# A change to a kernel

A Trainium2 kernel in raw Bass. Each change is traced through the code before it is run; then its result is given, and at the end why.

## The inputs

From the reference program:

~~~python
D_MODEL = 1024
BATCH = 1
SEQ = 256
DEPTH = 2
CHUNK = 64
N_A_LAYERS = DEPTH // 2
N_B_LAYERS = DEPTH - N_A_LAYERS
HEAD_DIM = 64
MIX_WIDTH = D_MODEL
MEM_HEADS = 4
MEM_WIDTH = MEM_HEADS * HEAD_DIM
MIXER_WIDTH = MIX_WIDTH - MEM_WIDTH
POOL_WINDOWS = (2, 4, 8, 16)
POOL_GROUPS = len(POOL_WINDOWS)
POOL_GROUP_WIDTH = MIXER_WIDTH // POOL_GROUPS
ATTN_HEADS = MIXER_WIDTH // HEAD_DIM
KV_HEADS = 4
GQA_GROUP = ATTN_HEADS // KV_HEADS
WINDOW = 128
WINDOW_CHUNKS = WINDOW // CHUNK
ROT_DIM = HEAD_DIM // 4
ROPE_THETA = 500000.0
D_FF = ((8 * D_MODEL // 3 + 127) // 128) * 128
N_MEM = 256
EPS = 1e-6
NEG_INF = -1e30
kernel_name = 'hybrid_pool_swa_sink_yoco_encoder'
_drawn_inputs = setup_inputs
def setup_inputs(seed: int = 0) -> dict:
    key = jax.random.key(seed)
    ks = jax.random.split(key, 26)
    def nrm(k, shape, fan_in):
        return jax.random.normal(k, shape, jnp.float32) * (fan_in ** -0.5)
    def gain(k, shape):
        return 1.0 + 0.05 * jax.random.normal(k, shape, jnp.float32)
    start = jax.random.randint(ks[2], (BATCH, 1), 0, 4096, dtype=jnp.int32) * CHUNK
    positions = (start + jnp.arange(SEQ, dtype=jnp.int32)[None, :]).astype(jnp.int32)
    return {
        'x': jax.random.normal(ks[0], (BATCH, SEQ, D_MODEL), jnp.float32),
        'mem': jax.random.normal(ks[1], (BATCH, N_MEM, D_MODEL), jnp.float32),
        'positions': positions,
        'ffn1_norm': gain(ks[3], (DEPTH, D_MODEL)),
        'ffn1_w_gate_up': nrm(ks[4], (DEPTH, D_MODEL, 2 * D_FF), D_MODEL),
        'ffn1_w_down': nrm(ks[5], (DEPTH, D_FF, D_MODEL), D_FF),
        'mix_norm': gain(ks[6], (DEPTH, D_MODEL)),
        'w_in': nrm(ks[7], (DEPTH, D_MODEL, MIX_WIDTH), D_MODEL),
        'w_out': nrm(ks[8], (DEPTH, MIX_WIDTH, D_MODEL), MIX_WIDTH),
        'pool_w': nrm(ks[9], (N_A_LAYERS, POOL_GROUPS, POOL_GROUP_WIDTH, POOL_GROUP_WIDTH), POOL_GROUP_WIDTH),
        'pool_scale': gain(ks[10], (N_A_LAYERS, MIXER_WIDTH)),
        'attn_q_norm': gain(ks[11], (N_B_LAYERS, HEAD_DIM)),
        'attn_sinks': 0.5 * jax.random.normal(ks[12], (N_B_LAYERS, ATTN_HEADS), jnp.float32),
        'kv_norm': gain(ks[13], (D_MODEL,)),
        'w_kv': nrm(ks[14], (D_MODEL, 2 * KV_HEADS * HEAD_DIM), D_MODEL),
        'k_norm': gain(ks[15], (HEAD_DIM,)),
        'mem_norm': gain(ks[16], (DEPTH, D_MODEL)),
        'w_mem_kv': nrm(ks[17], (DEPTH, D_MODEL, 2 * MEM_WIDTH), D_MODEL),
        'mem_q_norm': gain(ks[18], (DEPTH, HEAD_DIM)),
        'mem_k_norm': gain(ks[19], (DEPTH, HEAD_DIM)),
        'ffn2_norm': gain(ks[20], (DEPTH, D_MODEL)),
        'ffn2_w_gate_up': nrm(ks[21], (DEPTH, D_MODEL, 2 * D_FF), D_MODEL),
        'ffn2_w_down': nrm(ks[22], (DEPTH, D_FF, D_MODEL), D_FF),
    }
def setup_inputs(seed=0):
    import zlib
    import numpy as np
    out = dict(_drawn_inputs(seed))
    spreads = {}
    factors = {'attn_q_norm': 8.0,
     'attn_sinks': 8.0,
     'kv_norm': 7.912,
     'k_norm': 8.0,
     'mem_norm': 8.0,
     'mem_q_norm': 8.0,
     'mem_k_norm': 8.0}
    for name, (base, spread) in spreads.items():
        noise = np.random.default_rng([zlib.crc32(name.encode()), seed]).standard_normal(out[name].shape)
        drawn = base * np.exp(spread * noise) if base else spread * noise
        out[name] = __import__('jax').numpy.asarray(drawn.astype(out[name].dtype))
    for name, factor in factors.items():
        out[name] = (out[name] * factor).astype(out[name].dtype)
    return out
~~~

## The kernel

This version passes the check below. Parts that the changes do not touch are left out, as marked.

~~~python
from contextlib import ExitStack
import numpy as np
import concourse.bass as bass
from concourse import mybir
F32 = mybir.dt.float32
F32R = mybir.dt.float32r
I32 = mybir.dt.int32
ALU = mybir.AluOpType
ACT = mybir.ActivationFunctionType
AX = mybir.AxisListType
P = 128
D = 1024
S = 256
NT = S // P
KC = D // P
FF = ((8 * D // 3 + 127) // 128) * 128
FB = 256
STEPS = FF // FB
# ... lines 19 to 26 left out
GC = GW // 2
# ... lines 28 to 31 left out
EPS = 1e-6
# ... lines 33 to 44 stand in the diff
    return float(a), float(b), float(2 * np.pi - a - b)
STAGES = [("ffn0", 0), ("mkv0", 2), ("z0b", 2), ("z0a", 2), ("out0", 4), ("ffn1", 0), ("kv", 2),
          ("ffn2", 0), ("z1a", 2), ("mkv1", 2), ("z1b", 2), ("out1", 4), ("ffn3", 0)]
COLUMN_HALF = {"mkv0": 0, "mkv1": 0, "kv": 0, "z0a": 0, "z0b": 1, "z1a": 0, "z1b": 1}
def weight_slots():
    used = [0] * SLOTS
    base = 0
    units = {}
# ... lines 53 to 70 left out
UNIT = weight_slots()
# ... lines 72 to 75 left out
FOLLOWING = {name: after for (name, _), (after, _) in zip(STAGES, STAGES[1:] + [(None, 0)])}
GAIN_ROWS = [("ffn1_norm", 0, 2), ("mem_norm", 2, 2), ("mix_norm", 4, 2), ("ffn2_norm", 6, 2), ("kv_norm", 8, 1)]
GAINS = 9
FIRST_GAINS = 2
# ... lines 80 to 90 left out
HEADTS = [("mq0", 7, 1), ("mk0", 6, 0), ("k1", 6, 2), ("mk1", 1, 3)]
QUERIES = [(0, 0), (0, 1), (1, 0), (1, 1)]
QUERY_BANK = (6, 7, 1, 3)
ROUNDS = [("mem", 0, 0, MEMH, 2 * P), ("mem", 1, 0, MEMH, 2 * P),
          ("band", 0, 0, 8, P), ("band", 1, 0, 8, P), ("band", 0, 8, 4, P), ("mem", 0, 0, MEMH, 2 * P),
          ("band", 1, 8, 4, P), ("mem", 1, 0, MEMH, 2 * P)]
# ... lines 97 to 103 stand in the diff
def shape_constants():
    ident = np.eye(P, dtype=np.float32)
# ... lines 106 to 123 left out
def encoder_kernel(nc, a, out):
    with ExitStack() as ctx:
        def sb(name, shape, dt=F32):
            return ctx.enter_context(nc.sbuf_tensor(name, shape, dt))
        def sem(name):
            return ctx.enter_context(nc.semaphore(name))
        ps = ctx.enter_context(nc.psum_tensor("ps", [P, 8, 512], F32))
        w_raw = [sb(f"w_raw{s}", [P, 4, 512]) for s in range(SLOTS)]
        w_hi = [sb(f"w_hi{s}", [P, 4, 512], F32R) for s in range(SLOTS)]
        w_lo = [sb(f"w_lo{s}", [P, 4, 512], F32R) for s in range(SLOTS)]
        h = sb("h", [P, NT, D])
# ... lines 135 to 144 stand in the diff
        endT_lo = sb("endT_lo", [P, 2, NT, P], F32R)
        kv_sb = sb("kv_sb", [P, NT, 512])
# ... lines 147 to 155 left out
        qT = shared[:, 0:8 * S].rearrange("p (n t) -> p n t", n=8)
        probs = sb("probs", [P, 2, SOFT])
# ... lines 158 to 163 stand in the diff
        v_mixed = sb("v_mixed", [P, KVH * HD])
# ... lines 165 to 187 left out
        gain_col = sb("gain_col", [P, GAINS * KC])
# ... lines 189 to 192 left out
        gains_landed = [sem(f"gains_landed{g}") for g in range(2)]
        gains_turned = sem("gains_turned")
        gains_ready = sem("gains_ready")
# ... lines 196 to 200 left out
        first_x_lo = [sem(f"first_x_lo{t}") for t in range(NT)]
# ... lines 202 to 205 left out
        lo_ready = [sem(f"lo_ready{s}") for s in range(SLOTS)]
        weights_used = [sem(f"weights_used{s}") for s in range(SLOTS)]
        row_summed = sem("row_summed")
        row_scaled = sem("row_scaled")
# ... lines 210 to 212 left out
        split_lo = [[sem(f"split_lo{t}{b}") for b in range(2)] for t in range(NT)]
# ... lines 214 to 220 stand in the diff
        h_ready = [[sem(f"h_ready{t}{b}") for b in range(2)] for t in range(NT)]
        mkv_done = sem("mkv_done")
        mkv_ready = sem("mkv_ready")
        kv_done = sem("kv_done")
        kv_ready = sem("kv_ready")
# ... lines 226 to 258 left out
        def product_done(eng, t, first_done, count, unit):
            if t == 0:
                eng.wait_ge(first_done, count)
            else:
                all_used(eng, unit)
# ... lines 264 to 278 left out
        def split_no(name):
            return SPLITS.index(name) + 1
# ... lines 281 to 294 left out
        def row_scale(name, t):
            c = SUMS.index(name) * NT + t
            return row_rs[:, c:c + 1]
        def row_scaled_no(name, t):
            return SUMS.index(name) * NT + t + 1
# ... lines 300 to 305 left out
            return QUERIES.index((n, t)) + 1
# ... lines 307 to 313 stand in the diff
            kind, t, h0, nh, width = ROUNDS[r]
            return [(w * (nh // 2) + q, w, q, 2 * q + w) for w in range(2) for q in range(nh // 2)]
        def score_view(r):
            kind, t, h0, nh, width = ROUNDS[r]
            bank = ROUND_BANK[r]
# ... lines 319 to 512 left out
        def _(act):
# ... lines 514 to 550 left out
            def split(name, t, b):
                if name in SCALES:
                    act.wait_ge(scaled[t][b], scale_no(name, t, b))
                    src = scaled_view(t, b)
                else:
                    act.wait_ge(turned[t][b], turn_no(name))
# ... lines 557 to 576 stand in the diff
                    first_x_hi[0] if part == 0 else split_hi[0][0], 1)
            def split_gained(part):
                if part == 0:
                    act.wait_ge(first_turned[1], 1)
                else:
                    act.wait_ge(turned[1][0], turn_no("H0"))
                for kk in range(2):
                    k = 2 * part + kk
                    ins = nc.scalar.activation(tr_hi["main"][:, k, P:S], first_turned_view(1, part)[:, kk, :], ACT.Copy,
                                               scale=first_gain(k))
                ins.then_inc(first_x_hi[1] if part == 0 else split_hi[1][0], 1)
            def ffn(f, norm, after, behind=None):
# ... lines 589 to 637 stand in the diff
                    split(into, 0, 0)
                    row_sum(after, 0)
# ... lines 640 to 643 left out
            def head_copy(y):
                name, bank, g = HEADTS[y]
# ... lines 646 to 697 left out
            act.dma_start(ident[:, :], a["c_ident"]).then_inc(ident_landed, 16)
            act.dma_start(gain_rows[0], a["ffn1_norm"].rearrange("l (k p) -> (l k) p", p=P)).then_inc(gains_landed[0], 16)
            act.wait_ge(ones_ready, 1)
            nc.scalar.activation(table_scratch[:, :], table_scratch[:, :], ACT.Silu)
# ... lines 702 to 719 stand in the diff
# ... lines 720 to 765 left out
            split("H45", 0, 0)
            split("H45", 0, 1)
# ... lines 768 to 773 stand in the diff
# ... lines 774 to 807 left out
        def _(dve):
# ... lines 809 to 827 left out
            def low_first(k):
                s, _ = UNIT["ffn0", k // 4]
                if k % 2:
                    dve.wait_ge(hi_ready[s], k % 4 // 2 + 1)
                else:
                    dve.wait_ge(first_hi, k // 2 + 1)
                nc.vector.tensor_tensor(w_lo[s][:, k % 4, :], w_raw[s][:, k % 4, :], w_hi[s][:, k % 4, :].bitcast(F32),
                                        ALU.subtract).then_inc(lo_ready[s] if k % 2 else first_lo, 1)
            def low_unit(name, m, halves=(0, 1)):
                low(name, UNIT[name, m], unit_part(name, m)[1], halves)
            def scale(name, t, b):
                g = SPLIT_GAIN[name] * KC + 4 * b
                dve.wait_ge(turned[t][b], turn_no(name))
                if name == "H45":
                    dve.wait_ge(split_lo[t][b], split_no("K45"))
                    dve.wait_ge(split_hi[t][b], split_no("K45"))
                nc.vector.tensor_tensor(scaled_view(t, b), turned_view(name, t, b),
                                        gain_col[:, g:g + 4].unsqueeze(2).to_broadcast([P, 4, P]),
                                        ALU.mult).then_inc(scaled[t][b], 1)
            def split(name, t, b):
                dest = SPLIT_INTO.get(name, "main")
                hi = tr_hi[dest][:, 4 * b:4 * b + 4, t * P:(t + 1) * P]
                lo = tr_lo[dest][:, 4 * b:4 * b + 4, t * P:(t + 1) * P]
                dve.wait_ge(split_hi[t][b], split_no(name))
                nc.vector.tensor_tensor(lo, scaled_view(t, b) if name in SCALES else turned_view(name, t, b),
                                        hi.bitcast(F32), ALU.subtract).then_inc(split_lo[t][b], 1)
# ... lines 854 to 867 left out
                nc.vector.tensor_tensor(tr_lo["main"][:, first_half(part), 0:P], scaled_view(0, 0)[:, first_half(part), :],
                                        tr_hi["main"][:, first_half(part), 0:P].bitcast(F32), ALU.subtract).then_inc(
                    first_x_lo[0] if part == 0 else split_lo[0][0], 1)
            def split_gained(part):
                if part == 0:
                    dve.wait_ge(first_x_hi[1], 1)
                else:
                    dve.wait_ge(split_hi[1][0], split_no("H0"))
                for kk in range(2):
                    k = 2 * part + kk
                    ins = nc.vector.scalar_tensor_tensor(
                        out=tr_lo["main"][:, k, P:S], in0=first_turned_view(1, part)[:, kk, :], scalar=first_gain(k),
                        in1=tr_hi["main"][:, k, P:S].bitcast(F32), op0=ALU.mult, op1=ALU.subtract)
                ins.then_inc(first_x_lo[1] if part == 0 else split_lo[1][0], 1)
# ... lines 882 to 903 stand in the diff
            def ffn(f, norm, after, behind=None):
                name = f"ffn{f}"
# ... lines 906 to 965 stand in the diff
                split(into, 1, 0)
                split(into, 1, 1)
            def kv_copy(dst, done, ready, base, name, norm, bank, t):
                product_done(dve, t, done, base // NT + 1, UNIT[name, 1])
                dve.wait_ge(row_scaled, row_scaled_no(norm, t))
                nc.vector.tensor_scalar(dst[:, t, :], ps[:, bank + t, :], row_scale(norm, t), None,
                                        ALU.mult).then_inc(ready, 1)
# ... lines 973 to 1074 left out
            def output(r):
# ... lines 1076 to 1078 left out
                nc.vector.tensor_tensor(
# ... lines 1080 to 1082 left out
                    ALU.mult).then_inc(o_ready, 1)
            def split_out(name, l, after):
                r = SUM_STAGES.index(f"out{l}")
# ... lines 1086 to 1113 stand in the diff
            split_first(1)
# ... lines 1115 to 1125 stand in the diff
            def pool_output(t):
                for g in range(GROUPS):
                    dve.wait_ge(pool_y_done, t + 1)
                    nc.vector.scalar_tensor_tensor(
# ... lines 1130 to 1132 left out
                        op0=ALU.mult, op1=ALU.mult).then_inc(pool_y_ready, 1)
# ... lines 1134 to 1158 left out
            split("Y0", 1, 1)
            low_unit("out0", 2)
# ... lines 1161 to 1179 stand in the diff
                nc.vector.tensor_copy(v_mixed[CHUNK:P, :], kv_sb[CHUNK:P, 0, 256:512]).then_inc(mixed_ready, 1)
# ... lines 1181 to 1235 left out
        def _(pe):
# ... lines 1237 to 1241 left out
            def turn_first(t, part):
                pe.wait_ge(first_x_landed[t] if part == 0 else x_landed[t][0], 16)
                for kk in range(2):
                    k = 2 * part + kk
                    mm = pe.transpose(first_turned_view(t, part)[:, kk, :], h[:, t, k * P:(k + 1) * P], ident[:, :])
                mm.then_inc(first_turned[t] if part == 0 else turned[t][0], 1)
            def turn_h(name, t, b):
                if name == "H0":
                    pe.wait_ge(x_landed[t][b], 16)
                else:
                    pe.wait_ge(h_ready[t][b], STEP_OF[name])
                turn(name, h, t, b)
# ... lines 1254 to 1296 stand in the diff
                pe.matmul(dst, x_hi, wl, start=False, stop=False)
                return pe.matmul(dst, x_lo, wh, start=False, stop=stop)
            def product(units, turn, t, dst, src, split_name, wait_src, hook=None, chunks=range(KC)):
                for k in chunks:
                    s, c = units[k // 4]
                    kk = k % 4
                    if hook is not None:
                        hook(k)
                    if wait_src and kk == 0:
                        pe.wait_ge(split_lo[t][k // 4], split_no(split_name))
                    if t == 0 and kk % 2 == 0:
                        pe.wait_ge(lo_ready[s], (c + turn) * 2 + (kk // 2 + 1))
# ... lines 1309 to 1313 left out
            def projection(name, src, split_name, bank, done, t, hook=None):
                mm = product((UNIT[name, 0], UNIT[name, 1]), 0, t, ps[:, bank, :], src, split_name, True, hook)
                if t == 0:
                    mm.then_inc(done, 1)
            def late_tile(name):
                def hook(k):
                    if k == 2:
                        turn_h(name, 1, 0)
                    elif k == 4:
                        turn_h(name, 1, 1)
                return hook
            def ffn(f, norm, after, first_hook=None):
# ... lines 1326 to 1344 stand in the diff
                        pe.wait_ge(actT_lo_ready, c0 + c + 1)
                    pe.wait_ge(lo_ready[s], (used + c) * 2 + (fc + 1))
                    for t in range(NT):
                        xh, xl = actT_hi[:, fc, t, :], actT_lo[:, fc, t, :]
                        wh = [w_hi[s][:, 2 * fc + n, :] for n in range(2)]
                        wl = [w_lo[s][:, 2 * fc + n, :] for n in range(2)]
# ... lines 1351 to 1358 left out
                def end_bank(t, n):
                    s, used = UNIT[name, "end"]
                    for fc in range(2):
                        if (t, n) == (0, 0):
                            pe.wait_ge(lo_ready[s], used * 2 + (fc + 1))
                        mm = three(ps[:, SUM_BANK + 2 * t + n, :], endT_hi[:, fc, t, :], endT_lo[:, fc, t, :],
                                   w_hi[s][:, 2 * fc + n, :], w_lo[s][:, 2 * fc + n, :], False, fc == 1)
                        if (t, n) == (1, 1):
                            mm.then_inc(weights_used[s], 1)
                    if (t, n) != (1, 1):
                        mm.then_inc(sum_done, 1)
# ... lines 1370 to 1410 stand in the diff
                end_bank(0, 1)
                if after is None:
# ... lines 1413 to 1516 left out
            def out_ends(l, after, first=None, second=None):
# ... lines 1518 to 1527 left out
                out_part(l, 1, 0, 1, third)
# ... lines 1529 to 1535 stand in the diff
            def keep_warm(n):
                for _ in range(n):
# ... lines 1538 to 1540 left out
            pe.wait_ge(gains_landed[0], 16)
# ... lines 1542 to 1549 stand in the diff
            z0b = ("z0b", "main", "H2")
# ... lines 1551 to 1586 left out
            pe.wait_ge(split_lo[0][1], split_no("Y0"))
            out_part(0, 0, 1, 0)
            out_part(0, 1, 0, 0)
            pe.wait_ge(split_lo[1][1], split_no("Y0"))
# ... lines 1591 to 1598 stand in the diff
                if k == 6:
# ... lines 1600 to 1708 left out
~~~

## The check

Each version is built for the chip and then run in the instruction-level simulator with its race detector on. The run must end, and the outputs must be finite and agree with the reference within bounds. A version can fail by a data race, a semaphore race, a deadlock, NaN or inf, wrong values, a read of memory that it has not written, or a refusal by the build. The simulator fills memory that was never written with NaN and refuses most reads of bytes that still belong to an earlier tile.

## Change 1, to the kernel above

~~~diff
--- before.py
+++ after.py
@@ -33,12 +33,14 @@
 NEG_INF = -1e30
 SM_SCALE = HD ** -0.5
 SLOTS = 3
-WARM_PRODUCTS = (7, 3)
+WARM_PRODUCTS = (7, 4)
 MAGIC = 1.5 * 2.0 ** 23
 SUM_BANK = 0
 GU_BANK = 4
 TR_BANK = 6
-FIRST_BANKS = ((SUM_BANK, TR_BANK + 1), (SUM_BANK + 2, SUM_BANK + 3))
+FIRST_BANKS = ((SUM_BANK, SUM_BANK + 1), (SUM_BANK + 2, SUM_BANK + 3))
+RS_BANK = SUM_BANK + 1
+KV_BANK = GU_BANK + 2
 def two_pi_parts():
     a = np.floor(2 * np.pi * 2 ** 9) / 2 ** 9
     b = np.floor((2 * np.pi - a) * 2 ** 22) / 2 ** 22
@@ -97,7 +99,7 @@
 LAYER_ROUNDS = [(0, 2), (2, 8)]
 Z_ORDER = [(0, 1), (0, 0), (1, 0), (1, 1)]
 ROUND_BANK = (6, 4, 4, 6, 4, 6, 4, 6)
-Y_BANK = {("Y0", 0, 0): 0, ("Y0", 0, 1): 1, ("Y0", 1, 0): 2, ("Y0", 1, 1): 3,
+TURN_BANK = {("H0", 0, 1): 0, ("H0", 1, 1): 2, ("Y0", 0, 0): 0, ("Y0", 0, 1): 1, ("Y0", 1, 0): 2, ("Y0", 1, 1): 3,
           ("Y1", 0, 0): 0, ("Y1", 0, 1): 3, ("Y1", 1, 0): 2, ("Y1", 1, 1): 7}
 SMALL_LOADS = 23
 SOFT = 1024
@@ -135,10 +137,12 @@
         z = sb("z", [P, NT, D])
         ycat = sb("ycat", [P, NT, D])
         twice_keys = ycat[:, :, 0:KVH * 2 * HD].rearrange("p t (n w d) -> p t n w d", n=KVH, w=2)
-        tr_hi = {n: sb(f"{n}T_hi", [P, KC, S], F32R) for n in ("main", "side", "y")}
-        tr_lo = {n: sb(f"{n}T_lo", [P, KC, S], F32R) for n in ("main", "side", "y")}
-        silu_g = sb("silu_g", [P, NT, FB])
-        act_f = sb("act_f", [P, NT, FB])
+        both = sb("mainT", [P, KC, 2, S], F32R)
+        tr_hi = {n: sb(f"{n}T_hi", [P, KC, S], F32R) for n in ("side", "y")}
+        tr_lo = {n: sb(f"{n}T_lo", [P, KC, S], F32R) for n in ("side", "y")}
+        tr_hi["main"], tr_lo["main"] = both[:, :, 0, :], both[:, :, 1, :]
+        gate_up_f = sb("gate_up_f", [P, 2, 2, S])
+        silu_g, act_f = gate_up_f[:, 0, :, :], gate_up_f[:, 1, :, :]
         actT_hi = sb("actT_hi", [P, 2, NT, P], F32R)
         actT_lo = sb("actT_lo", [P, 2, NT, P], F32R)
         endT_hi = sb("endT_hi", [P, 2, NT, P], F32R)
@@ -158,6 +162,7 @@
         pT = sb("pT", [P, 2, SOFT])
         gain_rows = [pT[0:FIRST_GAINS * KC, 0, 0:P], pT[0:(GAINS - FIRST_GAINS) * KC, 0, P:2 * P]]
         squares = probs[:, 1, :]
+        rs_rows = pT[:, 1, 0:S]
         pooledT = [kv_sb[0:GC, :, :].rearrange("p t n -> p (t n)").rearrange("p (c t) -> p c t", c=8),
                    kT[0:GC, :, :].rearrange("p h t -> p (h t)").rearrange("p (c t) -> p c t", c=8)]
         ident = sb("ident", [P, P])
@@ -214,7 +219,12 @@
         gu_done = sem("gu_done")
         silu_ready = sem("silu_ready")
         act_ready = sem("act_ready")
-        act_turned = sem("act_turned")
+        parts_copied = sem("parts_copied")
+        gate_summed = sem("gate_summed")
+        up_summed = sem("up_summed")
+        gate_ready = sem("gate_ready")
+        rs_turned = sem("rs_turned")
+        rs_ready = sem("rs_ready")
         actT_hi_ready = sem("actT_hi_ready")
         actT_lo_ready = sem("actT_lo_ready")
         sum_done = sem("sum_done")
@@ -307,7 +317,7 @@
         def head_no(name):
             return HEADSUMS.index(name) + 1
         def turn_bank(name, t, b):
-            return TR_BANK + 1 if name == "M" else Y_BANK.get((name, t, b), SUM_BANK + 2 * t + b)
+            return TURN_BANK.get((name, t, b), SUM_BANK + 2 * t + b)
         def turned_view(name, t, b):
             return ps[:, turn_bank(name, t, b), :].rearrange("p (k t) -> p k t", k=4)
         def slots(r):
@@ -557,20 +567,29 @@
                     src = turned_view(name, t, b)
                 nc.scalar.copy(tr_hi[SPLIT_INTO.get(name, "main")][:, 4 * b:4 * b + 4, t * P:(t + 1) * P],
                                src).then_inc(split_hi[t][b], 1)
-            def silu(f, c, t, norm):
-                s, used = UNIT[f"ffn{f}", "gate"][1]
-                if t == 0:
+            def parts(f, c, fb):
+                if fb == 0:
                     act.wait_ge(gu_done, f * STEPS + c + 1)
                 else:
+                    s, used = UNIT[f"ffn{f}", "gate"][1]
                     act.wait_ge(weights_used[s], (used + c) * 2 + 2)
-                if isinstance(c, int) and c == 0:
-                    act.wait_ge(row_scaled, row_scaled_no(norm, t))
-                nc.scalar.activation(silu_g[:, t, :], ps[:, GU_BANK + t, 0:FB], ACT.Silu,
-                                     scale=row_scale(norm, t)).then_inc(silu_ready, 1)
-            def actT_high(e):
-                act.wait_ge(act_turned, e + 1)
+                if not isinstance(c, int) or c > 0:
+                    act.wait_ge(actT_lo_ready, f * STEPS + c)
+                nc.scalar.copy(gate_up_f[:, :, fb, :],
+                               ps[:, GU_BANK + 2 * fb:GU_BANK + 2 * fb + 2, S:2 * S]).then_inc(parts_copied, 1)
+            def silu(f, c, fb):
+                act.wait_ge(gate_ready, (f * STEPS + c) * 2 + (fb + 1))
+                nc.scalar.activation(silu_g[:, fb, :], silu_g[:, fb, :], ACT.Silu).then_inc(silu_ready, 1)
+            def scale_rows(f):
+                act.wait_ge(rs_turned, f + 1)
+                nc.scalar.copy(rs_rows, ps[:, RS_BANK, 0:S]).then_inc(rs_ready, 1)
+            def actT_high(f, c):
+                s, used = UNIT[f"ffn{f}", "down"]
+                act.wait_ge(act_ready, (f * STEPS + c) * 2 + 2)
+                if not isinstance(c, int) or c > 0:
+                    act.wait_ge(weights_used[s], (used + c) * 2)
                 nc.scalar.copy(actT_hi[:, :, :, :].rearrange("p c t n -> p (c t n)"),
-                               ps[:, TR_BANK, :]).then_inc(actT_hi_ready, 1)
+                               act_f[:, :, :].rearrange("p c n -> p (c n)")).then_inc(actT_hi_ready, 1)
             def split_first(part):
                 act.wait_ge(first_scaled, part + 1)
                 nc.scalar.copy(tr_hi["main"][:, first_half(part), 0:P], scaled_view(0, 0)[:, first_half(part), :]).then_inc(
@@ -589,49 +608,62 @@
                 name = f"ffn{f}"
                 gate = UNIT[name, "gate"]
                 e0 = f * STEPS
-                def step(c, first=False, mem=False):
-                    if not first:
-                        high(name, UNIT[name, "down"], None, turn=c - 1)
-                    if first and f == 0:
-                        high(name, gate[0], 0, (0,), turn=c + 1)
-                    silu(f, c, 0, norm)
-                    if first and f == 0:
-                        high(name, gate[0], 0, (1,), turn=c + 1)
-                    if not first:
-                        actT_high(e0 + c - 1)
+                def first_step():
+                    if f == 0:
+                        high(name, gate[0], 0, (0,), turn=1)
+                    scale_rows(f)
+                    if f == 0:
+                        act.wait_ge(gains_turned, 2)
+                        nc.scalar.copy(gain_col[:, FIRST_GAINS * KC:GAINS * KC],
+                                       ps[:, RS_BANK, S:S + (GAINS - FIRST_GAINS) * KC]).then_inc(gains_ready, 1)
+                    parts(f, 0, 0)
+                    silu(f, 0, 0)
+                    high(name, gate[0], 0, (1,) if f == 0 else (0, 1), turn=1)
+                    high(name, gate[1], 1, (0,), turn=1)
+                    if f == 0:
+                        parts(f, 0, 1)
+                        silu(f, 0, 1)
+                    high(name, gate[1], 1, (1,), turn=1)
+                    if f > 0:
+                        parts(f, 0, 1)
+                        silu(f, 0, 1)
+                def step(c, mem=False):
+                    actT_high(f, c - 1)
+                    high(name, UNIT[name, "down"], None, turn=c - 1)
+                    parts(f, c, 0)
+                    silu(f, c, 0)
                     if mem:
                         split("M", 0, 0)
-                    if not first or f > 0:
-                        high(name, gate[0], 0, turn=c + 1)
-                    silu(f, c, 1, norm)
+                        split("M", 0, 1)
+                    high(name, gate[0], 0, turn=c + 1)
                     if mem:
-                        split("M", 0, 1)
-                    high(name, gate[1], 1, turn=c + 1)
-                    if mem:
-                        act.wait_ge(gains_turned, 2)
-                        nc.scalar.copy(gain_col[:, FIRST_GAINS * KC:GAINS * KC],
-                                       ps[:, TR_BANK, 0:(GAINS - FIRST_GAINS) * KC]).then_inc(gains_ready, 1)
                         split("M", 1, 0)
                         split("M", 1, 1)
+                    high(name, gate[1], 1, turn=c + 1)
+                    parts(f, c, 1)
+                    silu(f, c, 1)
+                    if mem:
                         row_sum("M", 0)
                         row_sum("M", 1)
-                step(0, first=True)
+                first_step()
                 step(1, mem=f == 0)
                 if behind is not None:
                     behind()
                 with act.Fori(2, STEPS - 1) as i:
                     step(i)
                 last = STEPS - 1
+                actT_high(f, last - 1)
                 high(name, UNIT[name, "down"], None, turn=last - 1)
-                silu(f, last, 0, norm)
-                actT_high(e0 + last - 1)
+                parts(f, last, 0)
+                silu(f, last, 0)
                 high(name, UNIT[name, "end"], None)
-                silu(f, last, 1, norm)
                 if FOLLOWING[name] is not None:
                     high_unit(FOLLOWING[name], 0)
-                act.wait_ge(act_turned, e0 + last + 1)
+                parts(f, last, 1)
+                silu(f, last, 1)
+                act.wait_ge(act_ready, (e0 + last) * 2 + 2)
                 nc.scalar.copy(endT_hi[:, :, :, :].rearrange("p c t n -> p (c t n)"),
-                               ps[:, TR_BANK + 1, :]).then_inc(actT_hi_ready, 1)
+                               act_f[:, :, :].rearrange("p c n -> p (c n)")).then_inc(actT_hi_ready, 1)
                 if FOLLOWING[name] is not None:
                     high_unit(FOLLOWING[name], 1)
                     into = "K45" if after == "H45" else after
@@ -702,18 +734,19 @@
             act.wait_ge(gains_turned, 1)
             nc.scalar.copy(gain_col[:, 0:FIRST_GAINS * KC], ps[:, TR_BANK, 0:FIRST_GAINS * KC]).then_inc(gains_ready, 1)
             high_first(0)
+            act.wait_ge(gains_ready, 1)
+            split_gained(0)
             split_first(0)
-            split_gained(0)
             high_first(1)
             split_gained(1)
             split_first(1)
             high_first(2)
             high_first(3)
+            split("H0", 0, 1)
             high_first(4)
-            split("H0", 0, 1)
-            row_sum("H0", 0)
             high_first(5)
             split("H0", 1, 1)
+            row_sum("H0", 0)
             high_first(6)
             high_first(7)
             row_sum("H0", 1)
@@ -768,6 +801,11 @@
             high_unit("ffn2", 1)
             split("H45", 1, 0)
             split("H45", 1, 1)
+            for t in range(NT):
+                product_done(act, t, kv_done, 1, UNIT["kv", 1])
+                act.wait_ge(row_scaled, row_scaled_no("H45", t))
+                nc.scalar.activation(kv_sb[:, t, :], ps[:, KV_BANK + t, :], ACT.Copy,
+                                     scale=row_scale("H45", t)).then_inc(kv_ready, 1)
             ffn(2, "H45", "H7")
             high_unit("mkv1", 0)
             head_copy(2)
@@ -882,22 +920,35 @@
             def scaled_split(name, t, b):
                 scale(name, t, b)
                 split(name, t, b)
-            def gated(f, c, t, norm, turned_before):
-                dve.wait_ge(silu_ready, (f * STEPS + c) * 2 + (t + 1))
-                if turned_before is not None:
-                    dve.wait_ge(act_turned, turned_before)
+            def sums(f, c, fb):
+                bank = GU_BANK + 2 * fb
+                n = (f * STEPS + c) * 2 + (fb + 1)
+                dve.wait_ge(parts_copied, n)
+                nc.vector.tensor_tensor(silu_g[:, fb, :], ps[:, bank, 0:S], silu_g[:, fb, :],
+                                        ALU.add).then_inc(gate_summed, 1)
+                nc.vector.tensor_tensor(act_f[:, fb, :], ps[:, bank + 1, 0:S], act_f[:, fb, :],
+                                        ALU.add).then_inc(up_summed, 1)
                 if isinstance(c, int) and c == 0:
+                    dve.wait_ge(rs_ready, f + 1)
+                dve.wait_ge(gate_summed, n)
+                nc.vector.tensor_tensor(silu_g[:, fb, :], silu_g[:, fb, :], rs_rows, ALU.mult).then_inc(gate_ready, 1)
+            def gated(f, c, fb):
+                dve.wait_ge(silu_ready, (f * STEPS + c) * 2 + (fb + 1))
+                nc.vector.scalar_tensor_tensor(out=act_f[:, fb, :], in0=act_f[:, fb, :], scalar=0.5,
+                                               in1=silu_g[:, fb, :], op0=ALU.mult, op1=ALU.mult).then_inc(act_ready, 1)
+            def act_low(dst, e):
+                dve.wait_ge(actT_hi_ready, e + 1)
+                hi = actT_hi if dst is actT_lo else endT_hi
+                nc.vector.tensor_tensor(dst[:, :, :, :].rearrange("p c t n -> p (c t n)"),
+                                        act_f[:, :, :].rearrange("p c n -> p (c n)"),
+                                        hi[:, :, :, :].rearrange("p c t n -> p (c t n)").bitcast(F32),
+                                        ALU.subtract).then_inc(actT_lo_ready, 1)
+            def residual(r, norm, t, b):
+                sum_of(dve, r, t, b)
+                weight = 1.0
+                if norm is not None:
                     dve.wait_ge(row_scaled, row_scaled_no(norm, t))
-                nc.vector.scalar_tensor_tensor(out=act_f[:, t, :], in0=ps[:, GU_BANK + t, FB:2 * FB],
-                                               scalar=row_scale(norm, t), in1=silu_g[:, t, :],
-                                               op0=ALU.mult, op1=ALU.mult).then_inc(act_ready, 1)
-            def actT_low(e):
-                dve.wait_ge(actT_hi_ready, e + 1)
-                nc.vector.tensor_tensor(actT_lo[:, :, :, :].rearrange("p c t n -> p (c t n)"), ps[:, TR_BANK, :],
-                                        actT_hi[:, :, :, :].rearrange("p c t n -> p (c t n)").bitcast(F32),
-                                        ALU.subtract).then_inc(actT_lo_ready, 1)
-            def residual(r, weight, t, b):
-                sum_of(dve, r, t, b)
+                    weight = row_scale(norm, t)
                 part = h[:, t, b * 512:(b + 1) * 512]
                 nc.vector.scalar_tensor_tensor(out=part, in0=ps[:, SUM_BANK + 2 * t + b, :], scalar=weight, in1=part,
                                                op0=ALU.mult, op1=ALU.add).then_inc(h_ready[t][b], 1)
@@ -906,60 +957,74 @@
                 gate = UNIT[name, "gate"]
                 r = SUM_STAGES.index(name)
                 e0 = f * STEPS
-                def step(c, first=False, mem=False):
-                    if not first:
-                        low(name, UNIT[name, "down"], None, turn=c - 1)
-                    if first and f == 0:
-                        low(name, gate[0], 0, (0,), turn=c + 1)
-                    gated(f, c, 0, norm, None if first else e0 + c)
-                    if first and f == 0:
-                        low(name, gate[0], 0, (1,), turn=c + 1)
-                    if not first:
-                        actT_low(e0 + c - 1)
+                def first_step():
+                    if f == 0:
+                        low(name, gate[0], 0, (0,), turn=1)
+                    sums(f, 0, 0)
+                    if f == 0:
+                        low(name, gate[0], 0, (1,), turn=1)
+                    gated(f, 0, 0)
+                    if f == 0:
+                        sums(f, 0, 1)
+                        low(name, gate[1], 1, (0,), turn=1)
+                        gated(f, 0, 1)
+                        low(name, gate[1], 1, (1,), turn=1)
+                    else:
+                        low(name, gate[0], 0, turn=1)
+                        low(name, gate[1], 1, (0,), turn=1)
+                        sums(f, 0, 1)
+                        low(name, gate[1], 1, (1,), turn=1)
+                        gated(f, 0, 1)
+                def step(c, mem=False):
+                    act_low(actT_lo, e0 + c - 1)
+                    low(name, UNIT[name, "down"], None, turn=c - 1)
+                    sums(f, c, 0)
+                    gated(f, c, 0)
                     if mem:
                         split("M", 0, 0)
-                    if not first or f > 0:
-                        low(name, gate[0], 0, turn=c + 1)
-                    gated(f, c, 1, norm, None)
-                    if mem:
                         split("M", 0, 1)
-                    low(name, gate[1], 1, turn=c + 1)
+                    low(name, gate[0], 0, turn=c + 1)
                     if mem:
                         split("M", 1, 0)
                         split("M", 1, 1)
-                step(0, first=True)
+                    low(name, gate[1], 1, (0,), turn=c + 1)
+                    sums(f, c, 1)
+                    low(name, gate[1], 1, (1,), turn=c + 1)
+                    gated(f, c, 1)
+                first_step()
                 step(1, mem=f == 0)
                 if behind is not None:
                     behind()
                 with dve.Fori(2, STEPS - 1) as i:
                     step(i)
                 last = STEPS - 1
+                act_low(actT_lo, e0 + last - 1)
                 low(name, UNIT[name, "down"], None, turn=last - 1)
-                gated(f, last, 0, norm, e0 + last)
-                actT_low(e0 + last - 1)
+                sums(f, last, 0)
+                gated(f, last, 0)
                 low(name, UNIT[name, "end"], None)
-                gated(f, last, 1, norm, None)
-                if FOLLOWING[name] is not None:
-                    low_unit(FOLLOWING[name], 0)
-                dve.wait_ge(actT_hi_ready, e0 + last + 1)
-                nc.vector.tensor_tensor(endT_lo[:, :, :, :].rearrange("p c t n -> p (c t n)"), ps[:, TR_BANK + 1, :],
-                                        endT_hi[:, :, :, :].rearrange("p c t n -> p (c t n)").bitcast(F32),
-                                        ALU.subtract).then_inc(actT_lo_ready, 1)
+                sums(f, last, 1)
+                if after is not None:
+                    low_unit(FOLLOWING[name], 0, (0,))
+                gated(f, last, 1)
+                if after is not None:
+                    low_unit(FOLLOWING[name], 0, (1,))
+                act_low(endT_lo, e0 + last)
                 if after is None:
                     for t in range(NT):
-                        residual(r, 0.5, t, 0)
-                        residual(r, 0.5, t, 1)
+                        residual(r, norm, t, 0)
+                        residual(r, norm, t, 1)
                     return
                 into = "K45" if after == "H45" else after
                 low_unit(FOLLOWING[name], 1, (0,))
-                residual(r, 0.5, 0, 0)
-                residual(r, 0.5, 0, 1)
+                residual(r, norm, 0, 0)
+                residual(r, norm, 0, 1)
                 scale(into, 0, 0)
                 split(into, 0, 0)
                 low_unit(FOLLOWING[name], 1, (1,))
-                residual(r, 0.5, 1, 0)
+                residual(r, norm, 1, 0)
                 scale(into, 0, 1)
-                residual(r, 0.5, 1, 1)
+                residual(r, norm, 1, 1)
                 split(into, 0, 1)
                 scale(into, 1, 0)
                 scale(into, 1, 1)
@@ -1086,28 +1151,29 @@
                 low_unit(name, 0, (0,))
                 if l == 1:
                     probs_copy(7)
-                residual(r, 1.0, 0, 0)
+                residual(r, None, 0, 0)
                 if l == 1:
                     output(7)
                 low_unit(name, 0, (1,))
                 if l == 1:
                     split("Y1", 1, 1)
-                residual(r, 1.0, 0, 1)
+                residual(r, None, 0, 1)
                 scaled_split(after, 0, 0)
                 scale(after, 0, 1)
-                residual(r, 1.0, 1, 0)
+                residual(r, None, 1, 0)
+                low_unit(name, 1, (0,))
+                scale(after, 1, 0)
+                residual(r, None, 1, 1)
+                split(after, 1, 0)
+                scale(after, 1, 1)
                 split(after, 0, 1)
-                low_unit(name, 1, (0,))
-                residual(r, 1.0, 1, 1)
-                scale(after, 1, 0)
+                split(after, 1, 1)
                 low_unit(name, 1, (1,))
-                split(after, 1, 0)
-                scaled_split(after, 1, 1)
             dve.wait_ge(gains_ready, 1)
             scale_first(0)
             low_first(0)
+            split_gained(0)
             split_first(0)
-            split_gained(0)
             low_first(1)
             scale_first(1)
             split_gained(1)
@@ -1115,11 +1181,11 @@
             low_first(2)
             low_first(3)
             scale("H0", 0, 1)
-            low_first(4)
             split("H0", 0, 1)
             scale("H0", 1, 1)
+            low_first(4)
+            split("H0", 1, 1)
             low_first(5)
-            split("H0", 1, 1)
             low_first(6)
             low_first(7)
             ffn(0, "H0", "H2")
@@ -1161,19 +1227,18 @@
             low_unit("out0", 3)
             split_out("ffn1", 0, "H3")
             ffn(1, "H3", "H45", rope_tables)
-            low_unit("ffn2", 0)
-            kv = (kv_sb, kv_done, kv_ready, 0, "kv", "H45", GU_BANK)
-            kv_copy(*kv, 0)
             scale("H45", 0, 0)
             scale("H45", 0, 1)
+            low_unit("ffn2", 0, (0,))
             split("H45", 0, 0)
             split("H45", 0, 1)
-            kv_copy(*kv, 1)
-            low_unit("ffn2", 1)
             scale("H45", 1, 0)
+            low_unit("ffn2", 0, (1,))
+            split("H45", 1, 0)
             scale("H45", 1, 1)
-            split("H45", 1, 0)
+            low_unit("ffn2", 1, (0,))
             split("H45", 1, 1)
+            low_unit("ffn2", 1, (1,))
             def keys():
                 dve.wait_ge(kv_ready, NT)
                 nc.vector.tensor_copy(v_mixed[0:CHUNK, :], kv_sb[0:CHUNK, 1, 256:512]).then_inc(mixed_ready, 1)
@@ -1254,43 +1319,62 @@
             def turn_mem(t, b):
                 if (t, b) == (0, 0):
                     pe.wait_ge(mem_landed, 16)
-                else:
-                    last = 2 * t + b - 1
-                    pe.wait_ge(split_lo[last // 2][last % 2], split_no("M"))
+                elif (t, b) == (0, 1):
+                    pe.wait_ge(rs_ready, 1)
+                    pe.wait_ge(gains_ready, 2)
                 turn("M", ycat, t, b)
-            def first_piece(k, t):
+            def turn_scales(f, norm):
+                pe.wait_ge(row_scaled, row_scaled_no(norm, NT - 1))
+                for t in range(NT):
+                    mm = pe.transpose(ps[:, RS_BANK, t * P:(t + 1) * P], row_scale(norm, t).to_broadcast([P, P]), ident[:, :])
+                mm.then_inc(rs_turned, 1)
+            def gate_products(units, k, fb, tile, start, stop):
+                s, _ = units[k // 4]
+                tokens = slice(0, S) if tile is None else slice(tile * P, (tile + 1) * P)
+                for j in range(2):
+                    dst = ps[:, GU_BANK + 2 * fb + j, :].rearrange("p (c t) -> p c t", c=2)
+                    cols = slice(j * FB + fb * P, j * FB + (fb + 1) * P)
+                    wh, wl = w_hi[s][:, k % 4, cols], w_lo[s][:, k % 4, cols]
+                    if not stop:
+                        pe.matmul(dst[:, :, tokens], wh, both[:, k, :, tokens], start=start, stop=False)
+                    mm = pe.matmul(dst[:, 0, tokens], wl, both[:, k, 0, tokens], start=False, stop=False)
+                    if stop:
+                        mm = pe.matmul(dst[:, :, tokens], wh, both[:, k, :, tokens], start=False, stop=True)
+                return mm
+            def first_piece(k, fb):
                 s, _ = UNIT["ffn0", k // 4]
-                kk = k % 4
-                if k == 0:
-                    pe.wait_ge(first_x_lo[t], 1)
-                elif k in (2, 4):
-                    pe.wait_ge(split_lo[t][k // 4], split_no("H0"))
-                if t == 0:
+                if fb == 0:
+                    for t in range(NT):
+                        if k == 0:
+                            pe.wait_ge(first_x_lo[t], 1)
+                        elif k in (2, 4):
+                            pe.wait_ge(split_lo[t][k // 4], split_no("H0"))
                     if k % 2:
-                        pe.wait_ge(lo_ready[s], kk // 2 + 1)
+                        pe.wait_ge(lo_ready[s], k % 4 // 2 + 1)
                     else:
                         pe.wait_ge(first_lo, k // 2 + 1)
-                mm = three(ps[:, GU_BANK + t, :], tr_hi["main"][:, k, t * P:(t + 1) * P], tr_lo["main"][:, k, t * P:(t + 1) * P],
-                           w_hi[s][:, kk, :], w_lo[s][:, kk, :], k == 0, k == KC - 1)
-                if t == 1 and kk % 2 == 1:
+                mm = gate_products(UNIT["ffn0", "gate"], k, fb, None, k == 0, k == KC - 1)
+                if fb == 1 and k % 2 == 1:
                     mm.then_inc(weights_used[s], 1)
-                if t == 0 and k == KC - 1:
+                if fb == 0 and k == KC - 1:
                     mm.then_inc(gu_done, 1)
             def first_step():
-                first_piece(0, 0)
                 turn_first(0, 1)
                 turn_first(1, 1)
-                first_piece(0, 1)
-                first_piece(1, 0)
-                first_piece(1, 1)
-                turn_h("H0", 0, 1)
-                first_piece(2, 0)
-                first_piece(2, 1)
-                turn_h("H0", 1, 1)
-                first_piece(3, 0)
-                for k in range(4, KC):
+                for k in range(KC - 2):
                     first_piece(k, 0)
-                    first_piece(k - 1, 1)
+                    first_piece(k, 1)
+                    if k == 1:
+                        turn_h("H0", 0, 1)
+                    elif k == 2:
+                        turn_h("H0", 1, 1)
+                first_piece(KC - 2, 0)
+                turn_scales(0, "H0")
+                pe.wait_ge(gains_landed[1], 16 * (len(GAIN_ROWS) - 1))
+                pe.transpose(ps[:, RS_BANK, S:S + (GAINS - FIRST_GAINS) * KC], gain_rows[1],
+                             ident[0:(GAINS - FIRST_GAINS) * KC, 0:(GAINS - FIRST_GAINS) * KC]).then_inc(gains_turned, 1)
+                first_piece(KC - 1, 0)
+                first_piece(KC - 2, 1)
                 first_piece(KC - 1, 1)
             def three(dst, x_hi, x_lo, wh, wl, start, stop):
                 pe.matmul(dst, x_hi, wh, start=start, stop=False)
@@ -1326,19 +1410,38 @@
                 name = f"ffn{f}"
                 gate = UNIT[name, "gate"]
                 c0 = f * STEPS
-                def gate_up(c, t, first=False, hook=None):
-                    if not first or f > 0:
-                        pe.wait_ge(act_ready, (c0 + c) * 2 + (t - 1))
-                    mm = product(gate, c, t, ps[:, GU_BANK + t, :], "main", norm, first, hook)
-                    if t == 0:
+                def gate_up(c, fb, hook=None):
+                    if not isinstance(c, int) or c > 0:
+                        pe.wait_ge(up_summed, (c0 + c) * 2 + (fb - 1))
+                    for k in range(KC):
+                        s, used = gate[k // 4]
+                        if hook is not None:
+                            hook(k)
+                        if fb == 0 and k % 2 == 0:
+                            pe.wait_ge(lo_ready[s], (used + c) * 2 + (k % 4 // 2 + 1))
+                        mm = gate_products(gate, k, fb, None, k == 0, k == KC - 1)
+                        if fb == 1 and k % 2 == 1:
+                            mm.then_inc(weights_used[s], 1)
+                    if fb == 0:
                         mm.then_inc(gu_done, 1)
-                def turn_act(c, bank):
-                    pe.wait_ge(act_ready, (c0 + c) * 2 + 2)
-                    for fc in range(2):
-                        for t in range(NT):
-                            mm = pe.transpose(ps[:, bank, (fc * NT + t) * P:(fc * NT + t + 1) * P],
-                                              act_f[:, t, fc * P:(fc + 1) * P], ident[:, :])
-                    mm.then_inc(act_turned, 1)
+                def first_gate_up(hook):
+                    for t in range(NT):
+                        pe.wait_ge(split_lo[t][0], split_no(norm))
+                        for k in range(KC // 2):
+                            s, used = gate[0]
+                            if t == 0 and k % 2 == 0:
+                                pe.wait_ge(lo_ready[s], used * 2 + (k // 2 + 1))
+                            if t == 0 and hook is not None:
+                                hook(k)
+                            gate_products(gate, k, 0, t, k == 0, False)
+                    for t in range(NT):
+                        pe.wait_ge(split_lo[t][1], split_no(norm))
+                    for k in range(KC // 2, KC):
+                        s, used = gate[1]
+                        if k % 2 == 0:
+                            pe.wait_ge(lo_ready[s], used * 2 + (k % 4 // 2 + 1))
+                        mm = gate_products(gate, k, 0, None, False, k == KC - 1)
+                    mm.then_inc(gu_done, 1)
                 def down(c, fc, first=False):
                     s, used = UNIT[name, "down"]
                     if fc == 0:
@@ -1370,41 +1473,35 @@
                 if f == 0:
                     first_step()
                 else:
-                    if name == "ffn2":
-                        pe.wait_ge(kv_ready, 1)
-                    gate_up(0, 0, first=True, hook=first_hook)
+                    first_gate_up(first_hook)
                     if name == "ffn2":
                         pe.wait_ge(kv_ready, NT)
-                    gate_up(0, 1, first=True)
+                    turn_scales(f, norm)
+                    gate_up(0, 1)
+                def memory_turns(k):
+                    if k == 4:
+                        turn_mem(1, 0)
+                        turn_mem(1, 1)
                 gate_up(1, 0)
-                turn_act(0, TR_BANK)
                 if f == 0:
                     turn_mem(0, 0)
-                gate_up(1, 1)
+                    turn_mem(0, 1)
+                gate_up(1, 1, memory_turns if f == 0 else None)
                 if f == 0:
-                    turn_mem(0, 1)
+                    for t in range(NT):
+                        for b in range(2):
+                            pe.wait_ge(split_lo[t][b], split_no("M"))
                 down(0, 0, first=True)
-                if f == 0:
-                    turn_mem(1, 0)
-                    pe.wait_ge(gains_landed[1], 16 * (len(GAIN_ROWS) - 1))
-                    pe.transpose(ps[:, TR_BANK, 0:(GAINS - FIRST_GAINS) * KC], gain_rows[1],
-                                 ident[0:(GAINS - FIRST_GAINS) * KC, 0:(GAINS - FIRST_GAINS) * KC]).then_inc(gains_turned, 1)
                 down(0, 1)
-                if f == 0:
-                    turn_mem(1, 1)
-                    pe.wait_ge(gains_ready, 2)
                 last = STEPS - 1
                 with pe.Fori(2, last) as i:
                     gate_up(i, 0)
-                    turn_act(i - 1, TR_BANK)
                     gate_up(i, 1)
                     down(i - 1, 0)
                     down(i - 1, 1)
                 gate_up(last, 0)
-                turn_act(last - 1, TR_BANK)
                 gate_up(last, 1)
                 down(last - 1, 0)
-                turn_act(last, TR_BANK + 1)
                 down(last - 1, 1)
                 pe.wait_ge(actT_lo_ready, c0 + last + 1)
                 end_bank(0, 0)
@@ -1529,7 +1626,7 @@
                 out_part(l, 1, 1, 1, fourth)
             def end_tile(name):
                 def hook(k):
-                    if k == 4:
+                    if k == 3:
                         turn_h(name, 1, 1)
                 return hook
             pe.wait_ge(warm_ready, 1)
@@ -1542,8 +1639,8 @@
             pe.transpose(ps[:, TR_BANK, 0:FIRST_GAINS * KC], gain_rows[0],
                          ident[0:FIRST_GAINS * KC, 0:FIRST_GAINS * KC]).then_inc(gains_turned, 1)
             turn_first(0, 0)
+            turn_first(1, 0)
             keep_warm(WARM_PRODUCTS[1])
-            turn_first(1, 0)
             ffn(0, "H0", "H2")
             projection("mkv0", "side", "M", GU_BANK, mkv_done, 0, late_tile("H2"))
             projection("mkv0", "side", "M", GU_BANK + 1, mkv_done, 1)
@@ -1591,8 +1688,8 @@
             out_part(0, 1, 1, 0)
             out_ends(0, "H3")
             ffn(1, "H3", "H45", end_tile("H3"))
-            projection("kv", "y", "K45", GU_BANK, kv_done, 0, late_tile("H45"))
-            projection("kv", "y", "K45", GU_BANK + 1, kv_done, 1)
+            projection("kv", "y", "K45", KV_BANK, kv_done, 0, late_tile("H45"))
+            projection("kv", "y", "K45", KV_BANK + 1, kv_done, 1)
             ffn(2, "H45", "H7")
             def late_and_keys(k):
                 late_tile("H7")(k)
~~~

### Trace

1. The hunks in order.
   - Constants: `FIRST_BANKS` becomes (0,1),(2,3). `RS_BANK` is 1, `KV_BANK` is 6, and `TURN_BANK` adds H0 at banks 0 and 2.
   - Buffers: `both` interleaves the hi and lo of "main". `gate_up_f` holds `silu_g` and `act_f`, and `rs_rows` lies in `pT[:, 1, 0:256]`.
   - Semaphores: `act_turned` goes; `parts_copied`, `gate_summed`, `up_summed`, `gate_ready`, `rs_turned` and `rs_ready` come.
   - `turn_bank`: "M" moves from bank 7 to banks 0 to 3.
   - ScalarE: `parts`, `silu`, `scale_rows`, `actT_high`, `first_step`, `step`, start order, kv copy.
   - VectorE: `sums`, `gated`, `act_low`, `residual` with a row scale, split order.
   - TensorE: `turn_scales`, `gate_products`, `first_piece`, `gate_up`, `first_gate_up`, memory turns, `end_tile` at k 3, warm-up order, kv at banks 6 and 7.

2. Does reusing bank 0 for H0 (0,1) overwrite the first turned piece? `turn_h("H0", 0, 1)` comes after `first_piece(1, ...)`. TensorE has by then passed `first_x_lo[0]` ≥ 1 at k = 0, incremented by `split_first(0)`, which VectorE issues after `scale_first(0)`. Bank 2 is similar: `first_x_lo[1]` comes from VectorE's `split_gained(0)`, which waited for ScalarE's `first_x_hi[1]`. Both reads are finished before the overwrite.

3. `RS_BANK` is also bank 1, where `turn_first(0, 1)` writes. `first_piece(2, 0)` waits on `split_lo[0][0]`, so that data has been consumed before `turn_scales` after `first_piece(6, 0)`. The row scales are [P,1] broadcast to [P,P] as the data operand; the transpose puts each token's scale along the free axis in every partition. This is the layout that `rs_rows` needs in `sums`.

4. `turn_scales` ends with `.then_inc(rs_turned, 1)`. ScalarE's `scale_rows(0)` then reads `ps[:, 1, 0:256]`. TensorE goes on to wait `gains_landed[1]` and transposes into `ps[:, 1, 256:312]`. Does anything hold that transpose until the read ends? TensorE first awaits `rs_ready` in `turn_mem(0, 1)`, which is later. The bytes are disjoint, but the bank and the partitions are shared. The Trainium skill's PSUM page says that a TensorE write and a ScalarE read of one bank and quadrant collide even at disjoint columns. The printed code does not order the pair; an overlap depends on timing and on whether the check looks at banks here.

5. The memory turns: (0,0) goes to bank 0 and (0,1) to bank 1 after `rs_ready` ≥ 1 and `gains_ready` ≥ 2; (1,0) and (1,1) go to banks 2 and 3. `down(0, 0, first=True)` starts the sums in banks 0 to 3 only after four waits on `split_lo[t][b]` for "M". Those accumulators are safe from the turns.

6. The normal gate accumulation, k = 0 to 7, `tile` None. At k = 0 the first matmul has `start=True` and covers dst columns 0:512: wh·x_hi in 0:256, wh·x_lo in 256:512. The second adds wl·x_hi to 0:256. The middle pieces accumulate, and k = 7 does wl first and ends with wh at `stop=True`. `parts` copies 256:512, and `sums` adds 0:256. The three products are complete. Each of the two j values has its own bank: 4 and 5 for fb 0, 6 and 7 for fb 1.

7. Buffer recycling, c = 1: `parts(f, 1, 0)` waits `actT_lo_ready` ≥ f·STEPS+1, after `act_low` of step 0 has read `act_f`. VectorE's `gated` came before that, so `silu_g` is also free. A middle trip c = 5 waits for f·STEPS+5, and the last trip has the same form. `actT_high(f, 0)` needs `act_ready` ≥ f·STEPS·2+2, which is both feature blocks. For PSUM, `gate_up(c, fb)` waits `up_summed` ≥ (c0+c)·2+fb−1: at c = 1, fb = 0 that is one sum of step 0, so banks 4 and 5 have been read. `parts_copied` orders ScalarE's read of a bank before VectorE's.

8. The kv product uses banks 6 and 7, ScalarE copies them, and ffn2 writes 4 and 5 first. `kv_ready` ≥ NT stands before `gate_up(0, 1)`, so banks 6 and 7 are free by then.

9. Now `first_gate_up`, used for f = 1, 2 and 3. It runs `for t in range(NT)`, `for k in range(KC // 2)`, `gate_products(gate, k, 0, t, k == 0, False)`. The output is `dst[:, :, tokens]`. With t = 0, `tokens` is 0:128, giving bank columns 0:128 and 256:384. With t = 1, it is 128:256, giving 128:256 and 384:512. Both tiles write the same banks, 4 and 5.

10. Are two starts in one bank harmless here because their columns differ? The t = 0 pass has `start=True` at k = 0 and then accumulates k = 1, 2, 3, leaving the partial sums of contraction rows 0 to 511 for token tile 0. The t = 1 pass has `start=True` again at k = 0, into the same bank and all four quadrants. The PSUM page of the Trainium skill states that such a matmul clears the written-bits of the whole 2 KiB bank, not only of its own columns. The data of tile 0 stays, but its bits are now clear.

11. During t = 1, k = 0 to 3 set bits only on columns 128:256 and 384:512. Then the joint loop runs k = 4 to 7 with `tile` None and `start=False`. At k = 4, `pe.matmul(dst[:, :, tokens], wh, both[:, k, :, tokens], start=start, stop=False)` covers all 512 columns. Columns 128:256 and 384:512 have the bit set and add. Columns 0:128 and 256:384 have it clear and overwrite. The k = 0 to 3 contributions of tile 0 are lost, and k = 5 to 7 add onto the remnant. No later line restores them.

12. What is lost: in ffn1, ffn2 and ffn3, step 0, feature block 0, the gate and up of tokens 0 to 127 hold only half of their contraction. That is 128 of FF = 2816 features. On a chip the values would stay finite and pass through silu, the down product and the residual. 128/2816 is about 4.5 % of the hidden features, each mostly wrong, so the branch output of half the tokens moves by roughly a tenth or more in relative size. A kernel splitting the gate, up and down products into three float32r terms aims far finer than that.

13. ffn0 is not touched: `first_piece` calls `gate_products` with `tile` None, so there is one start per bank. `gate_up(0, 1)` and the later steps also have one start per bank.

14. Two faults stand. The lost half sum of steps 10 and 11 follows from program order on TensorE and occurs on every schedule, in three stages. The bank sharing of step 4 comes earlier in the run, but needs an overlap in time or a bank-level detector. The certain one ranks first: the run should end with finite outputs that disagree with the reference, with a PSUM bank conflict as the main alternative.

Verdict before the run: it gives wrong values (chance of passing: 7 in 100).

### Result

The version failed with a data race.

~~~text
PsumBankConflict: PSUM bank conflict (core 0): PE WRITE(ps) and the earlier Activation READ(ps) both use PSUM bank 1, partitions 0-31, and nothing orders them: the earlier instruction is Activation instruction #24 and engine PE is only synchronized with Activation instructions through #22.
Prior Instruction I-922 : ACT TensorCopy wait:S[rs_turned]>=1 out=[dt.float32@pT_set+1024:[[2048, 128], [1, 256]]] in=[dt.float32@ps_set+512:[[4096, 128], [1, 256]]]  update:S[rs_ready]++1
Current Instruction I-3291 :  PE Matmult wait:S[gains_landed1]>=64 out=[dt.float32@ps_set+768:[[4096, 128], [1, 56]]] in=[dt.float32@ident_set:[[128, 56], [1, 56]], dt.float32@pT_set+128:[[2048, 56], [1, 128]]] start_tensor_calc=True stop_tensor_calc=True is_transpose=True tile_size=(64, 128) tile_position=(0, 0)  update:S[gains_turned]++1
~~~

## Trying a fix

Step 4 found the reported conflict: `scale_rows(0)` reads bank 1, columns 0:256, before `rs_ready`; the gains transpose writes 256:312 after only `gains_landed1` at 64. It must wait for `rs_ready`. Steps 10 and 11 found the second fault, tile 1's repeated start, so only tile 0 may start.

~~~diff
--- before.py
+++ after.py
@@ -1371,4 +1371,5 @@
                 first_piece(KC - 2, 0)
                 turn_scales(0, "H0")
+                pe.wait_ge(rs_ready, 1)
                 pe.wait_ge(gains_landed[1], 16 * (len(GAIN_ROWS) - 1))
                 pe.transpose(ps[:, RS_BANK, S:S + (GAINS - FIRST_GAINS) * KC], gain_rows[1],
@@ -1434,5 +1435,5 @@
                             if t == 0 and hook is not None:
                                 hook(k)
-                            gate_products(gate, k, 0, t, k == 0, False)
+                            gate_products(gate, k, 0, t, t == 0 and k == 0, False)
                     for t in range(NT):
                         pe.wait_ge(split_lo[t][1], split_no(norm))
~~~

The wait puts the transpose after ScalarE's read. `scale_rows(0)` needs `rs_turned`, already issued, and a weight split whose products, `first_piece(1, 1)` or at most `first_piece(3, 1)`, were also issued, so no cycle is likely. Tile 0's start clears the bits of banks 4 and 5, so tile 1's first write overwrites its own columns and keeps tile 0's sums. The remaining risk is a later conflict, or an order in left-out lines, that the first stop hid. Chance of passing: 80 in 100.

The patched version passed the check.

The run confirms that the patched version passes the check; it was not run on a chip. The wait on `rs_ready` cures the bank conflict. It gives up the overlap of ScalarE's row-scale copy with the gains transpose and `first_piece(KC - 1, 0)`; placing wait and transpose after that piece would likely keep the latter. The `t == 0 and k == 0` hunk follows the written-bits rule, but no run tested it alone. The forecast's account of the weight split partly guesses at left-out lines.

## Why change 1 failed

The deciding rule, on the Trainium skill's PSUM page, goes by bank and 32-partition quadrant, so disjoint columns need an order too. Before the change the gains transpose wrote bank 6 after `down(0, 0, first=True)`, whose wait on `actT_lo_ready` came after ScalarE's and VectorE's reads of that bank.

On a chip. A run could give wrong results: the skill states that such an overlap raises `PSUM_COLLISION` and mostly gives the reader wrong data. Whether the two overlap in time here is not run.

The trace in hindsight. Step 4 found the exact pair, then left it open with "an overlap depends on timing and on whether the check looks at banks here". Step 14 ranked it below the lost sums. One thing in view was not used: the check runs a race detector, which looks for missing order. Step 4 itself had shown that no order exists in the printed code, so the conflict needed no lucky overlap. It also sits in ffn0's `first_step`, before `first_gate_up` runs at all.

Steps 9 to 11 describe a real second fault by the zero-region rule that step 10 quotes. Its numerical effect is not run, because the run stopped first, and the patched version no longer has it. Step 12 shows no step from its 4.5 % to "roughly a tenth", so that size is an estimate.

To carry over. When a change puts two TensorE results into one PSUM bank and a shared 32-partition quadrant, check that every later write there is ordered after the earlier ScalarE or VectorE read, even at disjoint columns. A missing order found there counts as a race without asking whether the accesses happen to overlap, and faults should be ranked by which stage runs first.
